# A change to a kernel

A Trainium2 kernel in raw Bass. Each change is traced through the code before it is run; then its result is given, and at the end why.

## The inputs

From the reference program:

~~~python
D_MODEL = 1024
BATCH = 1
SEQ = 512
DEPTH = 2
DEC_BATCH = 8
DEC_SEQ = 4
PAST_LEN = 2048
PAGE_SIZE = 128
F32 = jnp.float32
BRANCH_WIDTH = D_MODEL // 2
N_BRANCH = 4
A_HEAD_DIM = 64
A_HEADS = BRANCH_WIDTH // A_HEAD_DIM
A_KV_HEADS = A_HEADS // 2
IDX_HEADS = 8
IDX_DIM = 64
TOPK_MAX = 256
Q_BLOCK = 128
R_HEADS = 4
R_DK = BRANCH_WIDTH // R_HEADS
R_DV = BRANCH_WIDTH // R_HEADS
R_CHUNK = 128
ROPE_BASE = 10000.0
H_HEADS = 4
H_DK = 128
H_DV = BRANCH_WIDTH // H_HEADS
H_CHUNK = 64
MIN_FORGET = 1e-30
M_HEAD_DIM = 64
M_HEADS = BRANCH_WIDTH // M_HEAD_DIM
M_INNER = M_HEADS * M_HEAD_DIM
M_GROUPS = 2
M_STATE = 128
M_CONV = 4
M_CHUNK = 128
M_CONV_DIM = M_INNER + 2 * M_GROUPS * M_STATE
D_FF = -(-8 * D_MODEL // (3 * 256)) * 256
RMS_EPS = 1e-6
GN_EPS = 1e-6
MASK_VALUE = -1e30
SPLIT_POINTS = tuple(sum(SPLIT_SIZES[:i + 1]) for i in range(len(SPLIT_SIZES) - 1))
D_IN = sum(SPLIT_SIZES)
kernel_name = 'hybrid_dsa_retnet_hgrn2_mamba2_step'
~~~

The reference program's inputs, by name, type and shape:

~~~text
x_prompt: float32 [1, 512, 1024]
x_sample: float32 [8, 4, 1024]
cache_k: float32 [2, 160, 128, 4, 64]
cache_v: float32 [2, 160, 128, 4, 64]
cache_kidx: float32 [2, 160, 128, 64]
state_ret: float32 [2, 8, 4, 128, 128]
state_hgrn: float32 [2, 8, 4, 128, 128]
state_ssm: float32 [2, 8, 8, 64, 128]
state_conv: float32 [2, 8, 3, 1024]
page_table: int32 [8, 16]
norm1_g: float32 [2, 1024]
w_in: float32 [2, 1024, 11344]
q_norm_g: float32 [2, 64]
k_norm_g: float32 [2, 64]
lb_param: float32 [2, 512]
hgrn_norm_g: float32 [2, 128]
A_log: float32 [2, 8]
dt_bias: float32 [2, 8]
D_skip: float32 [2, 8]
conv_w: float32 [2, 4, 1024]
conv_b: float32 [2, 1024]
ssm_norm_g: float32 [2, 512]
w_branch: float32 [2, 4, 512, 1024]
w_out: float32 [2, 1024, 1024]
norm2_g: float32 [2, 1024]
w_gu: float32 [2, 1024, 5632]
w_down: float32 [2, 2816, 1024]
~~~

## The kernel

This version passes the check below. Parts that the changes do not touch are left out, as marked.

~~~python
from contextlib import ExitStack
import numpy as np
import concourse.bass as bass
from concourse import mybir
ALU = mybir.AluOpType
ACT = mybir.ActivationFunctionType
F32 = mybir.dt.float32
I32 = mybir.dt.int32
AX = mybir.AxisListType.X
P = 128
DM = 1024
SEQ = 512
# ... lines 13 to 15 left out
NS = NB * TS
NT = SEQ // P
T = SEQ + NS
# ... lines 19 to 112 left out
def trunk(nc, inp, out):
    es = ExitStack()
    with es:
        sems, stage_sems, stage_stack = {}, {}, [None]
        def S(name):
            if name in LAYER_SEMS:
                if name not in sems:
                    sems[name] = es.enter_context(nc.semaphore(name))
                return sems[name]
            if name not in stage_sems:
                stage_sems[name] = stage_stack[0].enter_context(nc.semaphore(name))
            return stage_sems[name]
        def part(run, *args):
            with ExitStack() as stack:
                stage_stack[0] = stack
                run(*args)
                with nc.Block() as block:
                    @block.sync
                    def _(sp):
                        for sem in stage_sems.values():
                            sp.sem_clear(sem)
# ... lines 134 to 136 left out
        def bc(ap, axis, n):
            u = ap.unsqueeze(axis)
            shape = list(u.shape)
            shape[axis] = n
            return u.broadcast_to(shape)
# ... lines 142 to 156 left out
        ps = [es.enter_context(nc.psum_tensor(f"ps{i}", [P, 512], F32)) for i in range(8)]
        xT = xT_[:, :].rearrange("p (c t) -> p c t", c=KC)
        hT = hT_[:, :].rearrange("p (c t) -> p c t", c=KC)
        brT = brT_[:, :].rearrange("p (c t) -> p c t", c=16)
        slot = [ring_[:, i * 4096:(i + 1) * 4096] for i in range(2)]
        def K(name):
            return cst[:, C[name][0]:C[name][0] + C[name][1]]
        ident, ones, tri, after = K("ident"), K("ones"), K("tri"), K("after")
# ... lines 165 to 173 left out
            def take(self, *dims):
                n = int(np.prod(dims))
                a = self.t[:, self.at:self.at + n]
                self.at += n
                assert self.end is None or self.at <= self.end, self.at
                if len(dims) == 1:
                    return a
                names = "abcd"[:len(dims)]
                return a.rearrange(f"p ({' '.join(names)}) -> p {' '.join(names)}",
                                   **{x: d for x, d in zip(names, dims)})
# ... lines 184 to 190 left out
        class Chain:
            def __init__(self, name):
                self.sem, self.n = S(name), 0
            def link(self, eng, ins):
                ins.then_inc(self.sem, 1)
                self.n += 1
                eng.wait_ge(self.sem, self.n)
# ... lines 198 to 255 left out
        table = []
        END = {}
        for name, _, _ in jobs:
            if name[:2] in ("gu", "dn"):
                continue
            if name[:2] in ("ga", "wb", "wo", "iq", "xb", "c0"):
                by = "dve" if name[:2] in ("wb", "wo") else "act"
                table += [(name, False, dc * P, half, 4 if name[:2] == "wb" else KC, by) for dc in range(4) for half in range(2)]
# ... lines 264 to 269 stand in the diff
        def spilled_by(name, w):
            n = sum(2 if row[0] == "c1" else 1 for row in table[:END[name]] if row[0] not in ("aq", "akv", "iq", "ikiw"))
            return 16 * len(range(w, n, 4))
        def in_strips(k):
            name, natural, at, _, _, _ = table[k]
            return natural and at == NT and jobs[J[name]][2] == 512
        def taken_by(k):
            return "taken_" + table[k][5], sum(1 for row in table[:k + 1] if row[5] == table[k][5])
        def product(pe, k, c):
            name, natural, at, half, kn, _ = table[k]
            j = J[name]
            if c == 0:
                if k == 0 or table[k - 1][0] != name:
# ... lines 283 to 294 stand in the diff
                if in_strips(k):
                    for x in range(4):
                        mm = pe.matmul(bank[x * NS:x * NS + NS, 0:P], hT[:, c, t0:t0 + m], slot3(j)[:, c, x * P:x * P + P],
                                       start=(c == 0), stop=(c == kn - 1))
                else:
                    mm = pe.matmul(bank[0:m, 0:w], hT[:, c, t0:t0 + m], slot3(j)[:, c, 0:w], start=(c == 0), stop=(c == kn - 1))
            else:
                if name[:2] == "wb":
                    src = brT[:, 4 * jobs[j][1][0] + c, half * HALF:half * HALF + HALF]
# ... lines 304 to 307 left out
                mm = pe.matmul(bank[:, 0:HALF], slot3(j)[:, c, at:at + P], src, start=(c == 0), stop=(c == kn - 1))
# ... lines 309 to 311 left out
        def take_act(act, k):
            name, natural, at, half, _, by = table[k]
# ... lines 314 to 320 stand in the diff
            if name == "aq" and in_strips(k):
                for x in range(4):
                    ins = act.activation(keep_at["qn"][0:m, at, x * P:x * P + P], bank[x * NS:x * NS + NS, 0:P], ACT.Copy)
            elif name == "akv" and in_strips(k):
                for x in range(4):
                    dst = keep_at["kn" if x < 2 else "vn"][0:m, at, x % 2 * P:x % 2 * P + P]
                    ins = act.activation(dst, bank[x * NS:x * NS + NS, 0:P], ACT.Copy)
            elif name == "aq":
                ins = act.activation(keep_at["qn"][0:m, at, :], bank[0:m, :], ACT.Copy)
            elif name == "akv":
                act.activation(keep_at["kn"][0:m, at, :], bank[0:m, 0:256], ACT.Copy)
                ins = act.activation(keep_at["vn"][0:m, at, :], bank[0:m, 256:512], ACT.Copy)
            elif name == "iq":
                ins = act.activation(keep_at["iqT"][:, at // P, t], bank[:, 0:HALF], ACT.Copy)
            elif name == "ikiw":
                for u in range(2):
                    act.activation(keep_at["ikd"][0:m, at, u, :], bank[0:m, 0:64], ACT.Copy)
                ins = act.activation(keep_at["iwn"][0:m, at, :], bank[0:m, 64:72], ACT.Copy, scale=8 ** -0.5)
            elif name[:4] == "gate":
                dst = gates[int(name[5])]
                if name == "gate01" and at == 0 and half == 0:
                    act.wait_ge(S("x_saved"), 16)
                ins = act.activation(dst[:, at // P, t], bank[:, 0:HALF], ACT.Copy)
# ... lines 344 to 349 left out
            else:
# ... lines 351 to 353 left out
                st = stage[:, i * 512:i * 512 + 512]
# ... lines 355 to 364 left out
                else:
                    row = 8 if name == "z" else int(name[1]) + (4 if name[0] == "c" else 0)
# ... lines 367 to 370 left out
                    else:
                        ins = act.activation(st[0:m, :], bank[0:m, :], fn)
                        dst, src = (spill[row, t0:t0 + m, :], st[0:m, :])
                spills[0] += 1
                if name == "c1":
# ... lines 376 to 379 left out
                    if in_strips(k):
                        ins = act.activation(st2[:, 0:P], bank[:, 0:P], ACT.Sigmoid, scale=-1.0)
                        dst2, src2 = (spill[4, t0:t0 + m, :].rearrange("t (x n) -> x t n", x=4), st2[:, 0:P])
                    else:
                        ins = act.activation(st2[0:m, :], bank[0:m, :], ACT.Sigmoid, scale=-1.0)
                        dst2, src2 = (spill[4, t0:t0 + m, :], st2[0:m, :])
                    spills[0] += 1
                ins.then_inc(S("taken_act"), 1)
                act.wait_ge(S("taken_act"), taken_by(k)[1])
# ... lines 389 to 394 left out
        def take_dve(dve, k):
            name, natural, at, half, _, by = table[k]
# ... lines 397 to 403 stand in the diff
                dve.wait_ge(S("taken_act"), taken_by(END[f"gate{n}{db}"] - 1)[1])
                gate = gates[db][:, at // P, t]
                dst = mg[:, db * 4 + at // P, t]
                if n == 0:
                    dve.tensor_tensor(dst, bank[:, 0:HALF], gate, ALU.mult).then_inc(S("taken_dve"), 1)
                else:
                    tm = merge_tmp[:, k % 2, :]
                    dve.tensor_tensor(tm, bank[:, 0:HALF], gate, ALU.mult).then_inc(S("taken_dve"), 1)
                    dve.wait_ge(S("taken_dve"), taken_by(k)[1])
# ... lines 413 to 415 left out
            elif name[:2] == "wo":
                dst = xT[:, jobs[J[name]][1] * 4 + at // P, t]
                if name == "wo0" and at == 0 and half == 0:
                    dve.wait_ge(S("x_left_back"), 16)
                if name == "wo1" and at == 0 and half == 0:
                    dve.wait_ge(S("x_back"), 16)
                dve.tensor_tensor(dst, dst, bank[:, 0:HALF], ALU.add).then_inc(S("taken_dve"), 1)
        done = {"pe": 0, "act": 0, "dve": 0}
        def fill_to(who, eng, upto):
            if who == "pe":
                for x in range(done["pe"], upto):
                    k = max(i for i in range(len(table)) if starts[i] <= x)
# ... lines 428 to 432 left out
        def take_to(who, eng, upto):
            for k in range(done[who], upto):
                if who == "act" and table[k][0][:4] == "gate" and table[k][5] == "act":
                    last = [i for i in range(k) if table[i][5] == "dve" and
                            table[i][0][3:] == table[k][0][5:]]
                    if last:
                        eng.wait_ge(S("taken_dve"), taken_by(last[-1])[1])
# ... lines 440 to 462 left out
        def prologue():
            ar = Arena(arena, 0, AN)
            xnat = ar.take(5, DM)
            with nc.Block() as block:
# ... lines 467 to 489 left out
                def _(act):
# ... lines 491 to 495 left out
                    act.activation(lbt[:, :], lbt[:, :], ACT.Exp).then_inc(S("lb_exp"), 1)
# ... lines 497 to 538 left out
        def rms_act(act):
# ... lines 540 to 543 left out
            act.activation(rstd, rstd, ACT.Exp, scale=-0.5).then_inc(S("rstd_ready"), 1)
        def load_params(sp, l):
# ... lines 546 to 548 left out
            def row(name):
# ... lines 550 to 557 left out
            for dst, name in ((gq, "q_norm_g"), (gk, "k_norm_g"), (ghg, "hgrn_norm_g"), (dtb, "dt_bias"),
                              (alog, "A_log"), (dskip, "D_skip"), (gssm, "ssm_norm_g")):
                sp.dma_start(dst, row(name)).then_inc(S("params_in"), 16)
        def stage_a(l):
# ... lines 562 to 607 left out
            with nc.Block() as block:
                @block.vector
                def _(dve):
                    for a, nh, ss, g, sem in ((qn, 8, ssq, gq, "q"), (kn, 4, ssk, gk, "k")):
                        a2 = a.rearrange("p t (h d) -> p (t h) d", d=64)
                        t2 = tmp.rearrange("p t n -> p (t n)")[:, 0:5 * nh * 64].rearrange("p (g d) -> p g d", d=64)
                        vch.link(dve, dve.tensor_tensor(t2, a2, a2, ALU.mult))
                        dve.tensor_reduce(ss, t2, AX, ALU.add).then_inc(S("qk_sq"), 1)
                        dve.wait_ge(S("qk_rstd"), 1 if sem == "q" else 2)
                        vch.link(dve, dve.tensor_tensor(a2, a2, bc(ss, 2, 64), ALU.mult))
                        dve.tensor_tensor(a2, a2, bc(g, 1, 5 * nh), ALU.mult).then_inc(S(sem + "_normed"), 1)
# ... lines 619 to 623 left out
                def _(act):
                    for i, ss in enumerate((ssq, ssk)):
                        act.wait_ge(S("qk_sq"), i + 1)
                        ach.link(act, act.activation(ss, ss, ACT.Ln, bias=eps, scale=1.0 / 64))
                        act.activation(ss, ss, ACT.Exp, scale=-0.5).then_inc(S("qk_rstd"), 1)
# ... lines 629 to 692 left out
            with nc.Block() as block:
# ... lines 694 to 756 left out
                def _(act):
                    for i in range(NT):
# ... lines 759 to 783 left out
                        act.activation(brT[:, 0:4, i * P:i * P + P], ps[5][:, :].rearrange("p (c t) -> p c t", c=4), ACT.Copy).then_inc(S("att_turn_taken"), 1)
# ... lines 785 to 831 left out
        def stage_a_sample(l, idx_at, keep, vn, kTs, iwn, qT, ikT, iqT):
# ... lines 833 to 856 left out
            def gather(pool, dst, name, b, c, sem):
                src = inp[name].rearrange("l n (k x) g d -> (l n k) (x g d)" if name != "cache_kidx" else "l n (k x) d -> (l n k) (x d)", x=4)
                at = bass.IndirectOffsetOnAxis(ap=rows_at[:, b * 4 + c:b * 4 + c + 1], axis=0)
                pool.indirect_dma_start(dst, None, src, at, bounds_check=n_rows - 1).then_inc(S(sem), 16)
# ... lines 861 to 866 left out
            with nc.Block() as block:
# ... lines 868 to 899 left out
                def _(pe):
# ... lines 901 to 974 left out
                    for u in range(10):
# ... lines 976 to 979 left out
                        pe.matmul(ps[4 + u % 2][:, 0:w], K("rep")[0:NS, g * P:g * P + P], score[0:NS, c * 512:c * 512 + w]).then_inc(S("bias_spread"), 1)
# ... lines 981 to 1017 left out
                def _(act):
# ... lines 1019 to 1049 left out
                    for g in range(2):
                        act.wait_ge(S("smax_ready"), g + 1)
                        act.activation(St[:, g, :], St[:, g, :], ACT.Exp, bias=mx[:, g:g + 1], accum_out=sm[:, g:g + 1]).then_inc(S("sexp_ready"), 1)
# ... lines 1053 to 1072 left out
                def _(dve):
# ... lines 1074 to 1102 left out
                    dve.tensor_tensor(score[0:NS, PAST:LK], score[0:NS, PAST:LK], K("neg_s")[0:NS], ALU.add).then_inc(S("bias_ready"), 1)
# ... lines 1104 to 1125 left out
        def stage_retention(l):
# ... lines 1127 to 1132 left out
            t1, t2 = ar.take(512), ar.take(512)
# ... lines 1134 to 1140 left out
            share = Share("wb01", [6] + [1] * 25)
            job0 = J["wb01"] - 1
            with nc.Block() as block:
                @block.tensor
                def _(pe):
                    def turn(i):
                        m = tiles[i][1]
                        pe.wait_ge(S("b_qk_ready"), i + 1)
                        for bank, src in ((ps[0], qr), (ps[1], kr)):
                            for h in range(4):
                                mm = pe.transpose(bank[:, h * m:h * m + m], src[0:m, h * P:h * P + P], ident[0:m, 0:m])
                        mm.then_inc(S("b_turned"), 1)
                    share.point("pe", pe)
                    turn(0)
                    for i, (t0, m) in enumerate(tiles):
# ... lines 1156 to 1161 stand in the diff
                        share.point("pe", pe)
                        pe.wait_ge(S("b_weights"), i + 1)
                        if last:
# ... lines 1165 to 1186 left out
                                        pe.wait_ge(S("b_state_new"), n - 1)
                                    pe.matmul(ps[n % 2][:, :], kd[i % 2][0:NS, h * P:h * P + P],
                                              Vx[0:NS, half * 4:half * 4 + 4, :].rearrange("p b e -> p (b e)")).then_inc(S("b_state_add"), 1)
# ... lines 1190 to 1199 stand in the diff
                @block.scalar
                def _(act):
                    def take_turned(i):
# ... lines 1203 to 1209 left out
                    for i, (t0, m) in enumerate(tiles):
# ... lines 1211 to 1214 left out
                        share.point("act", act)
                        act.wait_ge(S("b_sq"), i + 1)
                        ach.link(act, act.activation(sm[0:m, 1, :], sm[0:m, 1, :], ACT.Ln, bias=eps[0:m], scale=1.0 / P))
# ... lines 1218 to 1224 stand in the diff
                def _(dve):
                    hv = lambda a, m: a[0:m, :].rearrange("p (h d) -> p h d", h=4)
                    L = vch.link
                    def rotate(i):
# ... lines 1229 to 1231 left out
                        cs = bc(K("cos").rearrange("p (t f) -> p t f", t=5)[0:m, i, :], 1, 4)
                        sn = bc(K("sin").rearrange("p (t f) -> p t f", t=5)[0:m, i, :], 1, 4)
# ... lines 1234 to 1243 left out
                        L(dve, dve.tensor_tensor(hv(qr, m), hv(qr, m), bc(K("rq_s" if last else "rq")[0:m], 2, P), ALU.mult))
                        dve.tensor_tensor(hv(kd[i % 2], m), hv(kr, m), bc(K("rk_s" if last else "rk")[0:m], 2, P), ALU.mult).then_inc(S("b_qk_ready"), 1)
                    share.point("dve", dve)
                    rotate(0)
                    for i, (t0, m) in enumerate(tiles):
# ... lines 1249 to 1251 left out
                        dve.tensor_tensor(A[0:m, 0:4 * m], ps[2][0:m, 0:4 * m], K("rdec_s" if last else "rdec")[0:m], ALU.mult).then_inc(S("b_weights"), 1)
                        share.point("dve", dve)
                        if last:
                            dve.wait_ge(S("b_turn_taken"), i + 1)
                            msk = K("qmask").rearrange("p (b t) -> p b t", b=NB)
                            for h in range(4):
                                if h >= 1:
                                    dve.wait_ge(S("b_q_mask_used"), h)
                                dve.tensor_tensor(qm, bc(qT[:, h * NS:h * NS + NS], 1, NB), msk, ALU.mult).then_inc(S("b_q_masked"), 1)
                            for h in range(4):
                                if h >= 1:
                                    dve.wait_ge(S("b_state_add"), 2 * h)
                                dve.tensor_tensor(Vx[0:NS], bc(v(4)[0:NS, h * P:h * P + P], 1, NB), bc(K("seqhot")[0:NS], 2, P), ALU.mult).then_inc(S("b_v_masked"), 1)
                                for half in range(2):
# ... lines 1266 to 1269 left out
                                    st = S0[:, half * 4:half * 4 + 4, h, :]
# ... lines 1271 to 1297 left out
                        dve.tensor_tensor(t2[0:m, :], t2[0:m, :], g(i)[0:m, :], ALU.mult).then_inc(S("b_y"), 1)
# ... lines 1299 to 1302 left out
                def _(sp):
                    for w in range(4):
                        sp.wait_ge(S(f"spilled{w}"), spilled_by("r3", w))
                    for i, (t0, m) in enumerate(tiles):
                        if i >= 2:
                            sp.wait_ge(S("b_y"), i - 1)
                        sp.dma_start(inputs[0:m, i % 2], spill[0:4, t0:t0 + m, :].rearrange("j t n -> t j n")).then_inc(S(f"b_tile_in{i % 2}"), 16)
# ... lines 1310 to 1326 left out
        def stage_hgrn(l):
# ... lines 1328 to 1339 left out
            st = Arena(stage, 0, 4 * 512)
# ... lines 1341 to 1362 left out
            with nc.Block() as block:
                @block.gpsimd
                def _(pool):
                    pool.memset(A, 0.0).then_inc(S("c_A_zero"), 1)
                    for i in range(4):
# ... lines 1368 to 1370 left out
                        pool.tensor_tensor(g4, g4, bc(ghg, 1, 4), ALU.mult).then_inc(S("c_gain"), 1)
# ... lines 1372 to 1376 left out
                    for half in range(2):
                        for h in range(4):
                            s0 = S0[:, half * 4:half * 4 + 4, h, :]
                            pool.tensor_tensor(s0, s0, bc(dec[:, half * 4:half * 4 + 4, h], 2, P), ALU.mult).then_inc(S("c_state_decayed"), 1)
                @block.tensor
                def _(pe):
                    def start_tile(i):
# ... lines 1384 to 1392 left out
                        pe.matmul(ps[5][:, :], after, sf(i)).then_inc(S("c_aft"), 1)
# ... lines 1394 to 1401 left out
                    def products(i, hp):
# ... lines 1403 to 1406 left out
                        t0 = i * P
                        for hh in range(2):
                            h = 2 * hp + hh
                            x = E[hp][:, hh]
                            for s in range(6):
                                bank = ps[1] if s < 4 else ps[2]
# ... lines 1413 to 1436 left out
                    def start_rows():
# ... lines 1438 to 1440 left out
                        pe.transpose(ps[5][:, P:2 * P], k_ht, ident).then_inc(S("c_k_turned"), 1)
# ... lines 1442 to 1508 left out
                    pe.transpose(ps[0][:, 0:P], ys, ident).then_inc(S("c_y_turned"), 1)
# ... lines 1510 to 1513 left out
                def _(act):
# ... lines 1515 to 1519 left out
                    def take_start(i):
# ... lines 1521 to 1527 left out
                        act.activation(kd[i % 2], ps[5][:, :], ACT.Exp).then_inc(S("c_kexp"), 1)
                    def decays(i, h):
# ... lines 1530 to 1533 left out
                        for half in range(2):
                            act.wait_ge(S("c_z"), 2 * (4 * i + h) + half + 1)
                            act.activation(E[hp][:, h % 2, 4 * half:4 * half + 4].rearrange("p s t -> p (s t)"), ps[(0, 5)[half]][:, :], ACT.Exp).then_inc(S("c_e"), 1)
# ... lines 1537 to 1545 left out
                    for i in range(4):
# ... lines 1547 to 1557 left out
                        else:
# ... lines 1559 to 1562 left out
                            act.activation(kds, ps[5][:, 0:P], ACT.Exp).then_inc(S("c_kexp"), 1)
                            act.wait_ge(S("c_z"), 33)
                            act.wait_ge(S("c_x"), 8)
                            act.activation(Es, ps[0][:, 0:416], ACT.Exp).then_inc(S("c_es"), 1)
# ... lines 1567 to 1575 left out
                        act.activation(sm[:, 1, :], sm[:, 1, :], ACT.Exp, scale=-0.5, bias=K("lns")).then_inc(S("c_rstd"), 1)
# ... lines 1577 to 1581 left out
                        act.activation(brT[:, 8:12, i * P:i * P + P], ps[2][:, :].rearrange("p (h t) -> p h t", h=4), ACT.Copy).then_inc(S("c_y_taken"), 1)
# ... lines 1583 to 1589 left out
                    act.activation(sm[:, 1, 0:1], sm[:, 1, 0:1], ACT.Exp, scale=-0.5, bias=K("lns")).then_inc(S("c_rstd"), 1)
                    share.point("act", act)
                    act.wait_ge(S("c_y_turned"), 5)
                    act.activation(brT[:, 8:12, SEQ:T], ps[0][:, 0:P].rearrange("p (h t) -> p h t", h=4), ACT.Copy).then_inc(S("c_y_taken"), 1)
# ... lines 1594 to 1597 left out
                def _(dve):
# ... lines 1599 to 1646 left out
                    for i in range(4):
                        forget(i + 1)
                        if i == 3:
                            for h in range(4):
                                row = k_ht[h * NS:h * NS + NS]
# ... lines 1652 to 1711 left out
                    dve.tensor_tensor(qm.rearrange("p b (h t) -> p b h t", h=4), bc(QDs, 1, NB), bc(msk, 2, 4), ALU.mult).then_inc(S("c_q_masked"), 1)
# ... lines 1713 to 1718 left out
                    dve.tensor_tensor(Vx, bc(v_ht, 1, NB), bc(K("hsel"), 2, P), ALU.mult).then_inc(S("c_v_spread"), 1)
# ... lines 1720 to 1734 left out
                def _(sp):
# ... lines 1736 to 1749 left out
                    for n, row in ((0, 4), (1, 7), (2, 6)):
                        for h in range(4):
                            sp.dma_start(s_in[h * NS:h * NS + NS, 0, n * P:n * P + P], spill[row, SEQ:T, h * P:h * P + P]).then_inc(S("c_rows_in"), 16)
# ... lines 1753 to 1757 left out
        def stage_ssm(l):
# ... lines 1759 to 1761 left out
            xc = ar.take(8, T)
# ... lines 1763 to 1773 left out
            ea = ar.take(8)
            share = Share("wb20", [4] + [1] * 8)
            with nc.Block() as block:
# ... lines 1777 to 1781 left out
                def _(dve):
                    L = vch.link
                    share.point("dve", dve)
                    dve.wait_ge(S("conv_in_taken"), 1)
                    dve.wait_ge(S("d_in"), 16 * 5)
                    L(dve, dve.tensor_copy(raws[:, :, :, 3:7], xs_in.rearrange("p c (b t) -> p c b t", b=NB)))
                    dve.tensor_copy(tail.rearrange("p c (b j) -> p c b j", b=NB), raws[:, :, :, 4:7]).then_inc(S("tail_ready"), 1)
                    L(dve, dve.tensor_tensor(ut, dt, bc(dtb, 1, 5), ALU.add))
                    L(dve, dve.tensor_scalar(au, ut, -1.0, None, ALU.mult))
# ... lines 1791 to 1797 stand in the diff
                        ap_, as_ = acc[:, c % 2, :], accs[:, c % 2, :].rearrange("p (b t) -> p b t", b=NB)
                        dve.tensor_scalar(ap_, raw[:, c, 0:SEQ], cw[:, 0, c:c + 1], cb[:, c:c + 1], ALU.mult, ALU.add)
                        L(dve, dve.tensor_scalar(as_, raws[:, c, :, 0:4], cw[:, 0, c:c + 1], cb[:, c:c + 1], ALU.mult, ALU.add))
# ... lines 1801 to 1809 left out
                def _(act):
# ... lines 1811 to 1814 left out
                    ins.then_inc(S("conv_in_taken"), 1)
                    act.preload_act_table_set(LN_EXP)
                    act.wait_ge(S("dt_abs"), 1)
                    act.activation(ea, alog, ACT.Exp)
                    ach.link(act, act.activation(au, au, ACT.Exp, scale=-1.0))
                    act.activation(au, au, ACT.Ln, bias=ones[:, 0:1]).then_inc(S("dt_log"), 1)
                    for c in range(8):
# ... lines 1822 to 1824 left out
                        act.activation(xc[:, c, 0:SEQ], acc[:, c % 2, :], ACT.Silu)
                        act.activation(xc[:, c, SEQ:T], accs[:, c % 2, :], ACT.Silu).then_inc(S("conv_taken"), 1)
# ... lines 1827 to 1834 left out
                def _(pe):
                    share.point("pe", pe)
                    pe.wait_ge(S("conv_in"), 16)
                    for c in range(8):
                        mm = pe.transpose(ps[4][:, c * 24:c * 24 + 24], cst_in[0:24, c * P:c * P + P], ident[0:24, 0:24])
                    mm.then_inc(S("conv_in_turned"), 1)
# ... lines 1841 to 1846 stand in the diff
                        at = c % 4 * P
                        pe.transpose(ps[c // 4][0:3, at:at + P], raw[:, c, SEQ:SEQ + 3], ident)
                        mm = pe.transpose(ps[2 + c // 4][0:24, at:at + P], tail[:, c, :], ident)
                    mm.then_inc(S("conv_state_turned"), 1)
                @block.sync
                def _(sp):
# ... lines 1853 to 1865 left out
                    stream(sp, J["wb21"] + 1, l)
# ... lines 1867 to 1871 left out
            h0 = Arena(brT_, 0, 8 * T).take(NB, 4, P)
            AW, W = ar.take(8 * P), ar.take(8 * P)
# ... lines 1874 to 1880 stand in the diff
            t = xw
            hs = (W[:, 0:512], AW[:, 0:512])
# ... lines 1883 to 1888 left out
            share = Share("wb21", [1, 4] + [2, 2, 2, 2, 1] * 5)
            job0 = J["wb21"] - 1
            with nc.Block() as block:
                @block.sync
                def _(sp):
                    for i, (t0, m) in enumerate(tiles):
                        if i >= 2:
                            sp.wait_ge(S("d_y"), i - 1)
                        sp.dma_start(z[0:m, i % 2, :], spill[8, t0:t0 + m, :]).then_inc(S(f"z_in{i % 2}"), 16)
# ... lines 1898 to 1902 left out
                    sp.wait_ge(S("ssm_new"), 8)
                    sp.dma_start(out["ssm_sample"][lay].rearrange("o b (q x) p s -> (x p) (o b q) s", x=2), h0.rearrange("p b q s -> p (b q) s")).then_inc(S("ssm_stored"), 16)
                    sp.wait_ge(S("ssm_prompt_ready"), 1)
                    sp.dma_start(out["ssm_prompt"][lay].rearrange("o b (q x) p s -> (x p) (o b q) s", x=2), hp.rearrange("p (q s) -> p q s", q=4)).then_inc(S("ssm_stored"), 16)
                @block.tensor
# ... lines 1908 to 1934 stand in the diff
                        mm.then_inc(S("d_seg_sums"), 1)
                        share.point("pe", pe)
# ... lines 1937 to 1942 left out
                        if not last:
                            for gg in range(2):
                                if i > 0:
                                    pe.matmul(ps[3][0:m, gg * 256:gg * 256 + 256], xc[:, 6 + gg, t0:t0 + m], hp[:, gg * 256:gg * 256 + 256])
                                mm = pe.matmul(ps[4][:, gg * 256:gg * 256 + 256], Bn[0:m, gg * P:gg * P + P], xw[0:m, gg * 256:gg * 256 + 256])
                            mm.then_inc(S("d_out"), 1)
                            front(i + 1)
                        else:
                            mm.then_inc(S("d_out"), 1)
                            pe.wait_ge(S("ssm_in"), 64)
                            def turn_state(b):
                                if b >= 2:
                                    pe.wait_ge(S("hs_taken"), b - 1)
                                for qq in range(4):
                                    mm = pe.transpose(ps[1 + b % 2 * 3][:, qq * P:qq * P + P], h0[:, b, qq, :], ident)
# ... lines 1958 to 1969 left out
                            for qq in range(4):
                                mm = pe.matmul(ps[1][:, qq * NB:qq * NB + NB], y[0:NS, qq * P:qq * P + P], K("seqhot")[0:NS])
                            mm.then_inc(S("ssm_decay_sums"), 1)
                            for n in range(8):
                                qq, half = n // 2, n % 2
# ... lines 1975 to 1981 stand in the diff
                        pe.wait_ge(S("d_y"), i + 1)
                        for c in range(4):
                            mm = pe.transpose(ps[5][:, c * m:c * m + m], y[0:m, c * P:c * P + P], ident[0:m, 0:m])
                        mm.then_inc(S("d_y_turned"), 1)
                        share.point("pe", pe)
                        if i == 3:
                            for qq in range(4):
                                mm = pe.transpose(ps[4][:, qq * P:qq * P + P], hp[:, qq * P:qq * P + P], ident)
                            mm.then_inc(S("hp_turned"), 1)
                    share.end("pe", pe)
                @block.scalar
# ... lines 1993 to 2004 stand in the diff
                    for i, (t0, m) in enumerate(tiles):
                        last = i == 4
                        act.wait_ge(S("d_seg_sums"), i + 1)
                        for half in range(2):
                            ins = act.activation(W[0:m, half * 4 * m:half * 4 * m + 4 * m], ps[3 + half][0:m, 0:4 * m], ACT.Exp)
# ... lines 2010 to 2012 left out
                        if last:
# ... lines 2014 to 2020 left out
                            act.activation(dec.rearrange("p q b -> p (q b)"), ps[1][:, 0:32], ACT.Exp).then_inc(S("ssm_decays"), 1)
# ... lines 2022 to 2026 left out
                        act.activation(ss[0:m, :], ss[0:m, :], ACT.Exp, scale=-0.5).then_inc(S("d_rstd"), 1)
# ... lines 2028 to 2031 left out
                        act.activation(brT[:, 12:16, t0:t0 + m], ps[5][:, 0:4 * m].rearrange("p (c t) -> p c t", c=4), ACT.Copy).then_inc(S("d_y_taken"), 1)
# ... lines 2033 to 2038 left out
                def _(dve):
# ... lines 2040 to 2042 left out
                    def segments(i):
                        m = tiles[i][1]
                        aft = K("after_s")[0:NS] if i == 4 else after
                        dve.tensor_tensor(AW[0:m, 0:8 * m].rearrange("p (h n) -> p h n", h=8), bc(aft, 1, 8), bc(a[0:m, i, :], 2, m), ALU.mult).then_inc(S("d_segs"), 1)
                    share.point("dve", dve)
                    segments(0)
                    share.point("dve", dve)
# ... lines 2050 to 2058 stand in the diff
                        dve.wait_ge(S("d_seg_exp"), i + 1)
                        L(dve, dve.tensor_tensor(v3(t_x, m, 8), v3(xn, m, 8), bc(dt[0:m, i, :], 2, 64), ALU.mult))
                        dve.tensor_tensor(W[0:m, 0:8 * m].rearrange("p (g h n) -> p g h n", g=2, h=4), W[0:m, 0:8 * m].rearrange("p (g h n) -> p g h n", g=2, h=4),
                                          bc(y[0:m, 0:2 * m].rearrange("p (g n) -> p g n", g=2), 2, 4), ALU.mult).then_inc(S("d_weights"), 1)
# ... lines 2063 to 2065 left out
                        if last:
                            msk = K("qmask").rearrange("p (b t) -> p b t", b=NB)
                            dve.tensor_copy(v3(y, NS, 8), bc(a[0:NS, 4, :], 2, 64)).then_inc(S("a_spread"), 1)
                            for gg in range(2):
                                ins = dve.tensor_tensor(CM[:, gg], bc(xc[:, 6 + gg, SEQ:T], 1, NB), msk, ALU.mult)
# ... lines 2071 to 2073 left out
                            for n in range(8):
                                qq, half = n // 2, n % 2
                                if n % 4 == 0:
                                    if n:
                                        dve.wait_ge(S("ssm_add"), 4)
                                    dve.tensor_tensor(Bx[0:NS], bc(Bn[0:NS, qq // 2 * P:qq // 2 * P + P], 1, NB), bc(K("seqhot")[0:NS], 2, P), ALU.mult).then_inc(S("b_masked"), 1)
# ... lines 2080 to 2086 stand in the diff
                                L(dve, dve.tensor_copy(hp[:, :], ps[4][:, :]))
                            else:
                                L(dve, dve.tensor_tensor(v3(hp, P, 8), v3(hp, P, 8), bc(ec[:, 2, :], 2, 64), ALU.mult))
                                L(dve, dve.tensor_tensor(hp[:, :], hp[:, :], ps[4][:, :], ALU.add))
                        dve.wait_ge(S(f"z_in{i % 2}"), 16 * (i // 2 + 1))
                        L(dve, dve.tensor_tensor(v3(t, m, 8), v3(xn, m, 8), bc(dskip[0:m, :], 2, 64), ALU.mult))
                        L(dve, dve.tensor_tensor(t[0:m, :], t[0:m, :], ps[5][0:m, :], ALU.add))
                        if i > 0:
                            L(dve, dve.tensor_tensor(v3(y, m, 8), ps[3][0:m, :].rearrange("p (k d) -> p k d", k=8), bc(ec[0:m, 0, :], 2, 64), ALU.mult))
# ... lines 2096 to 2104 left out
                        L(dve, dve.tensor_tensor(v3(y, m, 2), v3(y, m, 2), bc(ss[0:m, :], 2, 256), ALU.mult))
# ... lines 2106 to 2109 left out
        def stage_merge(l):
            with nc.Block() as block:
                @block.sync
                def _(sp):
                    stream(sp, J["wo0"] + 1, l)
                    sp.wait_ge(S("taken_dve"), taken_by(END["wb31"] - 1)[1])
# ... lines 2116 to 2127 left out
        def stage_ff(l):
# ... lines 2129 to 2141 left out
            order, free, bank_of, freed_by = {}, [(0, 0)] * 8, {}, {}
# ... lines 2143 to 2157 left out
            def bank(n, p):
# ... lines 2159 to 2180 left out
            with nc.Block() as block:
# ... lines 2182 to 2185 left out
                def _(pe):
                    rms_pe(pe)
                    for n, p in order:
# ... lines 2189 to 2191 left out
                        r11, r12, r21, r22, t1, t2, t4 = right(n)
# ... lines 2193 to 2213 left out
                def _(act):
                    rms_act(act)
                    def copy_p1(n):
# ... lines 2217 to 2221 left out
                        act.activation(part_of[n % 2][0], bank(n, 1), ACT.Copy).then_inc(S("p1_copied"), 1)
# ... lines 2223 to 2235 left out
                def _(dve):
# ... lines 2237 to 2248 left out
                    def right_sums(n, step):
                        r11, r12, r21, r22, t1, t2, t4 = right(n)
# ... lines 2251 to 2326 left out
        def epilogue():
            ar = Arena(arena, 0, AN)
            yn = ar.take(5, DM)
            with nc.Block() as block:
                @block.tensor
                def _(pe):
                    for u in range(10):
                        i, half = u // 2, u % 2
                        t0, m = tiles[i]
# ... lines 2336 to 2374 left out
~~~

## The check

Each version is built for the chip and then run in the instruction-level simulator with its race detector on. The run must end, and the outputs must be finite and agree with the reference within bounds. A version can fail by a data race, a semaphore race, a deadlock, NaN or inf, wrong values, a read of memory that it has not written, or a refusal by the build. The simulator fills memory that was never written with NaN and refuses most reads of bytes that still belong to an earlier tile.

## Change 1, to the kernel above

~~~diff
--- before.py
+++ after.py
@@ -264,6 +264,19 @@
             else:
                 table += [(name, True, tt, 0, KC, "act") for tt in range(5)]
             END[name] = len(table)
+        spare = {"aq": range(2, 8), "akv": range(2, 8), "iq": range(2, 8), "ikiw": range(2, 8), "r0": (5, 6, 7)}
+        for name in ("gate00", "gate01", "wb00", "gate10", "wb01", "gate21", "wb20"):
+            spare[name] = (5, 6, 7)
+        for name in ("gate30", "wb21"):
+            spare[name] = (2, 6, 7)
+        for name in ("gate31", "wb30", "wb31", "wo0", "wo1"):
+            spare[name] = range(8)
+        bank_of, bank_before, last_use = [], [], [-1] * 8
+        for k, row in enumerate(table):
+            b = min(spare.get(row[0], (6, 7)), key=lambda i: last_use[i])
+            bank_of.append(b)
+            bank_before.append(last_use[b])
+            last_use[b] = k
         starts = [0]
         for row in table:
             starts.append(starts[-1] + row[4])
@@ -283,12 +296,12 @@
                     arrived(pe, j)
                     if name == "wo0":
                         pe.wait_ge(S("merged"), 48)
-                if k >= 2:
-                    sem, n = taken_by(k - 2)
+                if bank_before[k] >= 0:
+                    sem, n = taken_by(bank_before[k])
                     pe.wait_ge(S(sem), n)
             if k == 0:
                 pe.wait_ge(S("h_ready"), c + 1)
-            bank = ps[6 + k % 2]
+            bank = ps[bank_of[k]]
             if natural:
                 t0, m = tiles[at]
                 w = jobs[j][2]
@@ -314,7 +327,7 @@
             if by != "act":
                 return
             act.wait_ge(S("proj_ready"), k + 1)
-            bank = ps[6 + k % 2]
+            bank = ps[bank_of[k]]
             t = slice(half * HALF, half * HALF + HALF)
             if natural:
                 t0, m = tiles[at]
@@ -397,7 +410,7 @@
             if by != "dve":
                 return
             dve.wait_ge(S("proj_ready"), k + 1)
-            bank = ps[6 + k % 2]
+            bank = ps[bank_of[k]]
             t = slice(half * HALF, half * HALF + HALF)
             if name[:2] == "wb":
                 n, db = jobs[J[name]][1]
@@ -1156,6 +1169,8 @@
                         last = i == 4
                         share.point("pe", pe)
                         pe.wait_ge(S("b_turn_taken"), i + 1)
+                        if i:
+                            pe.wait_ge(S("b_y_taken"), i)
                         for h in range(4):
                             mm = pe.matmul(ps[2][0:m, h * m:h * m + m], kT[:, h * m:h * m + m], qT[:, h * m:h * m + m])
                         mm.then_inc(S("b_scores"), 1)
@@ -1190,10 +1205,8 @@
                         share.point("pe", pe)
                         share.point("pe", pe)
                         pe.wait_ge(S("b_y"), i + 1)
-                        if i >= 1:
-                            pe.wait_ge(S("b_y_taken"), i)
                         for h in range(4):
-                            mm = pe.transpose(ps[5][:, h * m:h * m + m], t2[0:m, h * P:h * P + P], ident[0:m, 0:m])
+                            mm = pe.transpose(ps[2][:, h * m:h * m + m], t2[0:m, h * P:h * P + P], ident[0:m, 0:m])
                         mm.then_inc(S("b_y_turned"), 1)
                         share.point("pe", pe)
                     share.end("pe", pe)
@@ -1218,7 +1231,7 @@
                         act.activation(sm[0:m, 1, :], sm[0:m, 1, :], ACT.Exp, scale=-0.5).then_inc(S("b_rstd"), 1)
                         share.point("act", act)
                         act.wait_ge(S("b_y_turned"), i + 1)
-                        act.activation(brT[:, 4:8, t0:t0 + m], ps[5][:, 0:4 * m].rearrange("p (h t) -> p h t", h=4), ACT.Copy).then_inc(S("b_y_taken"), 1)
+                        act.activation(brT[:, 4:8, t0:t0 + m], ps[2][:, 0:4 * m].rearrange("p (h t) -> p h t", h=4), ACT.Copy).then_inc(S("b_y_taken"), 1)
                         share.point("act", act)
                     share.end("act", act)
                 @block.vector
@@ -1791,7 +1804,7 @@
                     dve.tensor_tensor(au, au, ut, ALU.max).then_inc(S("dt_abs"), 1)
                     dve.wait_ge(S("dt_log"), 1)
                     L(dve, dve.scalar_tensor_tensor(dt, ut, 0.0, au, ALU.max, ALU.add))
-                    dve.scalar_tensor_tensor(a, dt, -1.0, bc(ea, 1, 5), ALU.mult, ALU.mult)
+                    dve.scalar_tensor_tensor(a, dt, -1.0, bc(ea, 1, 5), ALU.mult, ALU.mult).then_inc(S("a_ready"), 1)
                     for c in range(8):
                         if c >= 2:
                             dve.wait_ge(S("conv_taken"), c - 1)
@@ -1841,6 +1854,13 @@
                     for c in range(8):
                         share.point("pe", pe)
                     share.end("pe", pe)
+                    pe.wait_ge(S("conv_in_taken"), 1)
+                    pe.wait_ge(S("a_ready"), 1)
+                    for i in range(4):
+                        for n, w in enumerate((tri, after, ones)):
+                            pe.matmul(ps[4][:, 256 + i * 24 + n * 8:256 + i * 24 + n * 8 + 8], w, a[:, i, :])
+                    for n, w in enumerate((K("tri_s"), K("after_s"))):
+                        pe.matmul(ps[4][0:NS, 352 + n * 8:352 + n * 8 + 8], w[0:NS], a[0:NS, 4, :])
                     pe.wait_ge(S("tail_ready"), 1)
                     pe.wait_ge(S("d_in"), 16 * 5)
                     for c in range(8):
@@ -1874,7 +1894,7 @@
             xn2, xw, hp, y = ar.take(2, 512), ar.take(512), ar.take(512), ar.take(512)
             t_x = AW[:, 512:1024]
             Bn2 = ar.take(2, 256)
-            ec2 = ar.take(2, 3, 8)
+            ecs = ar.take(5, 3, 8)
             wt = ar.take(8)
             ss = ar.take(2)
             dec = ar.take(4, NB)
@@ -1908,27 +1928,24 @@
                 def _(pe):
                     def front(i):
                         t0, m = tiles[i]
-                        triu, aft = (K("tri_s")[0:NS], K("after_s")[0:NS]) if i == 4 else (tri, after)
                         for c in range(4):
                             pe.transpose(ps[0][0:m, c * P:c * P + P], xc[:, c, t0:t0 + m], ident)
                         for c in range(2):
                             pe.transpose(ps[1][0:m, c * P:c * P + P], xc[:, 4 + c, t0:t0 + m], ident)
                         for c in range(2):
-                            pe.matmul(ps[2][0:m, c * m:c * m + m], xc[:, 4 + c, t0:t0 + m], xc[:, 6 + c, t0:t0 + m])
-                        pe.matmul(ps[2][0:m, 256:264], triu, a[0:m, i, :])
-                        mm = pe.matmul(ps[2][0:m, 264:272], aft, a[0:m, i, :])
-                        if i < 4:
-                            mm = pe.matmul(ps[2][:, 272:280], ones, a[:, i, :])
+                            mm = pe.matmul(ps[1][0:m, 256 + c * m:256 + c * m + m], xc[:, 4 + c, t0:t0 + m], xc[:, 6 + c, t0:t0 + m])
                         mm.then_inc(S("d_turned"), 1)
                     front(0)
                     share.point("pe", pe)
                     share.point("pe", pe)
                     for i, (t0, m) in enumerate(tiles):
-                        xn, Bn, ec = xn2[:, i % 2], Bn2[:, i % 2], ec2[:, i % 2]
+                        Bn = Bn2[:, i % 2]
                         last = i == 4
                         triu, aft = (K("tri_s")[0:NS], K("after_s")[0:NS]) if last else (tri, after)
                         if last:
                             pe.wait_ge(S("ssm_prompt_ready"), 1)
+                        if i == 0:
+                            pe.wait_ge(S("d_decays"), 1)
                         pe.wait_ge(S("d_segs"), i + 1)
                         for h in range(8):
                             mm = pe.matmul(ps[3 + h // 4][0:m, h % 4 * m:h % 4 * m + m], AW[0:m, h * m:h * m + m], triu)
@@ -1975,7 +1992,7 @@
                                 pe.wait_ge(S("b_masked"), qq // 2 + 1)
                                 if n >= 2:
                                     pe.wait_ge(S("ssm_new"), n - 1)
-                                pe.matmul(ps[(4, 2)[n % 2]][:, :], xw[0:NS, qq * P:qq * P + P],
+                                pe.matmul(ps[(4, 0)[n % 2]][:, :], xw[0:NS, qq * P:qq * P + P],
                                           Bx[0:NS, half * 4:half * 4 + 4, :].rearrange("p b s -> p (b s)")).then_inc(S("ssm_add"), 1)
                         share.point("pe", pe)
                         share.point("pe", pe)
@@ -1993,12 +2010,12 @@
                 def _(act):
                     def take_front(i):
                         m = tiles[i][1]
-                        k = 2 if i == 4 else 3
                         act.wait_ge(S("d_turned"), i + 1)
                         act.activation(xn2[0:m, i % 2, :], ps[0][0:m, :], ACT.Copy)
-                        act.activation(Bn2[0:m, i % 2, :], ps[1][0:m, 0:256], ACT.Copy)
-                        act.activation(ec2[0:m, i % 2, 0:k, :], ps[2][0:m, 256:256 + 8 * k].rearrange("p (k h) -> p k h", k=k), ACT.Exp).then_inc(S("d_taken"), 1)
+                        act.activation(Bn2[0:m, i % 2, :], ps[1][0:m, 0:256], ACT.Copy).then_inc(S("d_taken"), 1)
                     act.preload_act_table_set(LN_EXP)
+                    act.activation(ecs[:, 0:4].rearrange("p i k h -> p (i k h)"), ps[4][:, 256:352], ACT.Exp)
+                    act.activation(ecs[0:NS, 4, 0:2].rearrange("p k h -> p (k h)"), ps[4][0:NS, 352:368], ACT.Exp).then_inc(S("d_decays"), 1)
                     share.point("act", act)
                     take_front(0)
                     share.point("act", act)
@@ -2050,9 +2067,9 @@
                     for i, (t0, m) in enumerate(tiles):
                         last = i == 4
                         triu = K("tri_s")[0:NS] if last else tri
-                        xn, Bn, ec = xn2[:, i % 2], Bn2[:, i % 2], ec2[:, i % 2]
+                        xn, Bn, ec = xn2[:, i % 2], Bn2[:, i % 2], ecs[:, i]
                         dve.wait_ge(S("d_taken"), i + 1)
-                        cbm = ps[2][0:m, 0:2 * m].rearrange("p (g n) -> p g n", g=2)
+                        cbm = ps[1][0:m, 256:256 + 2 * m].rearrange("p (g n) -> p g n", g=2)
                         L(dve, dve.tensor_tensor(v3(y, m, 1)[:, 0, 0:2 * m].rearrange("p (g n) -> p g n", g=2), cbm, bc(triu, 1, 2), ALU.mult))
                         L(dve, dve.tensor_tensor(wt[0:m, :], ec[0:m, 1, :], dt[0:m, i, :], ALU.mult))
                         L(dve, dve.tensor_tensor(v3(xw, m, 8), v3(xn, m, 8), bc(wt[0:m, :], 2, 64), ALU.mult))
@@ -2080,7 +2097,7 @@
                                 dve.wait_ge(S("ssm_add"), n + 1)
                                 st = h0[:, half * 4:half * 4 + 4, qq, :]
                                 L(dve, dve.tensor_tensor(st, st, bc(dec[:, qq, half * 4:half * 4 + 4], 2, P), ALU.mult))
-                                dve.tensor_tensor(st, st, ps[(4, 2)[n % 2]][:, :].rearrange("p (b s) -> p b s", b=4), ALU.add).then_inc(S("ssm_new"), 1)
+                                dve.tensor_tensor(st, st, ps[(4, 0)[n % 2]][:, :].rearrange("p (b s) -> p b s", b=4), ALU.add).then_inc(S("ssm_new"), 1)
                             dve.wait_ge(S("ssm_new"), 8)
                         else:
                             if i == 0:
~~~

### Trace

1. The hunks, in order.
 - A `spare` map and the lists `bank_of`, `bank_before` and `last_use` replace the fixed bank `6 + k % 2` for table rows.
 - `product`, `take_act` and `take_dve` use `ps[bank_of[k]]`. The PE waits on the take of `bank_before[k]`.
 - Retention: y transposes move from ps[5] to ps[2]. The `b_y_taken` wait moves to before the scores.
 - Conv block: new semaphore `a_ready`; 14 new PE matmuls into ps[4] columns 256:368.
 - SSM tiles: `ec2` (2,3,8) becomes `ecs` (5,3,8). The C·B products move from ps[2] to ps[1] 256:512, and the decay sums leave `front`. New semaphore `d_decays`. The state adds use banks (4, 0) instead of (4, 2).

2. Bank choice. Each row takes, from its set, the bank with the oldest use. In set (6, 7), after 6 at k-2 and 7 at k-1, row k takes 6 with `bank_before` k-2, as before. The question is whether a set change can give k-1. Every set has at least two banks, whose last uses are distinct or -1, so the minimum is at most k-2. Example: rows k-3, k-2, k-1 on 6, 5, 7, then set (6, 7): row k takes 6 (k-3) and row k+1 takes 7 (k-1, which is two back). The PE therefore never waits for a later take than it did before, so no new cycle arises here.

3. The count waited for. `taken_by(bank_before[k])` gives the semaphore of the engine that took that row and its rank on that engine. Takes run in row order on each engine, so the value covers that row. Using the same function in `product` for any earlier row is sound. A value of -1 skips the wait; that happens on a bank's first table use in the layer, as k < 2 did.

4. Which stage runs which row. `Share("wb01", ...)` is in retention, `Share("wb20", ...)` in the conv block, `Share("wb21", ...)` in the tile block. The sets fit: gate00 to wb01 get (5,6,7) where retention has given up ps[5]; gate21 and wb20 get (5,6,7) in conv; gate30 and wb21 get (2,6,7) where the tile block has given up ps[2]; the rest get all eight in the merge. The job order is left out. So are the blocks in which aq to ikiw and r0 run, so what else holds banks 2 to 5 there is not printed.

5. Conv banks. The printed PE code writes ps[4] (columns 0:192) and, in the last loop, ps[0] to ps[3]. ps[5] is free for the rows. Nothing in that block's PE list touches 5.

6. Retention ps[2]. Tile 0: scores into ps[2], DVE reads them into `A` with `b_weights`, later `b_y`. PE waits `b_y >= 1`, so that read is over, then transposes into ps[2]; act copies and raises `b_y_taken` to 1. Tile 1: PE waits `b_y_taken >= 1` before scores. Tile 4: waits 4. No score overwrites an uncopied y. Is there a cycle? Act's copy for tile i-1 needs `b_y_turned = i`, issued before PE reaches tile i, and it precedes act's loop pass for tile i. The wait closes.

7. Conv matmuls. Act's read of ps[4] ends with `conv_in_taken`; PE waits for 1 before writing 256:368 of the same bank. `a` is written by the DVE instruction that now carries `a_ready`; PE waits for it. DVE reaches that line through `dt_abs` and `dt_log`, which act serves without any later PE work. PE's share points precede the wait. Columns: tile 3, n = 2 ends at 256+72+16+8 = 352; the sample pair ends at 368. Tile 4 uses only `a[0:NS, 4, :]` with `w[0:NS]`, the operands the old `front` used. Without `start` these are single products like their neighbours; nothing accumulates in that bank.

8. Reading the decays. Act's two Exps come first in the next block. Their input was written by PE in the preceding Block, the same boundary that `xc` crosses before `front(0)`. 96 columns in (i, k, h) order match the writes at 24·i + 8·n; 16 columns match tile 4. `ecs[:, 4, 2]` is never written; its only printed read, `ec[:, 2, :]`, is in the branch for tiles other than 4.
 - The first overwrite of ps[4] is the segment sums at i = 0; `pe.wait_ge(S("d_decays"), 1)` stands before it.
 - DVE's first read of `ec` follows `d_taken >= 1`, whose increment is later on act, a strict FIFO engine by the Trainium skill's page on TensorE; the old code published three activations with one increment likewise.

9. ps[1] shared by B transposes and C·B. Columns for m = 128: 256 to 384 and 384 to 512, so the bank is exactly full. Act reads 0:256, then `d_taken`; DVE reads 256: only after that wait, so the two engines do not meet in one bank, the collision that the Trainium skill's PSUM page warns of. Does `front(i + 1)` overwrite before DVE's read ends? It follows the tile's output products, which consume `W` after `d_weights`; DVE links the `cbm` read before that increment. PE's wait line is among those left out, but the old ps[2] depended on the same order. In tile 4, `turn_state` and the decay sums write ps[1] after the same point.

10. ps[0] in the state adds. In tile 4 it last held the transposes, copied before `d_taken = 5`, thus before `d_weights`. n = 1 writes ps[0]; DVE reads after `ssm_add >= 2`; n = 3 waits `ssm_new >= 2`. n = 7 waits 6. Both sides say (4, 0).

11. Names and space. PE loses `xn` and `ec`; the printed PE lines use neither. `ecs` adds 72 floats, 288 bytes per partition; the arena total cannot be formed, but growth is small.

12. Running ahead on rows. `merge_tmp[:, k % 2]` and `gates` are guarded by DVE links and by the explicit `taken_dve` wait in `take_to`, not by the bank wait, so more banks do not loosen them.

13. Weighing. No fault appears in the printed lines. The riskiest new access is the segment sums over ps[4], which holds the precomputed decays; `pe.wait_ge(S("d_decays"), 1)` closes it. What remains is the unprinted bank use in the attention stage and the arena's end. The forecast is a pass.

Verdict before the run: it passes the check (chance of passing: 80 in 100).

### Result

The version passed the check. It also gave the right result on a Trainium2 chip.

## Why change 1 passed

A near version failed with a data race:

~~~text
PsumBankConflict: PSUM bank conflict (core 0): DVE READ(ps5) and the earlier PE WRITE(ps5) both use PSUM bank 5, partitions 0-31, and nothing orders them: the earlier instruction is PE instruction #3365 and engine DVE is only synchronized with PE instructions through #3353.
Prior Instruction I-8730 :  PE Matmult out=[dt.float32@ps5_set+88:[[512, 128], [1, 8]]] in=[dt.float32@arena_set+64:[[17840, 128], [1, 8]], dt.float32@cst_set+128:[[3747, 128], [1, 128]]] start_tensor_calc=True stop_tensor_calc=True tile_size=(128, 128) tile_position=(0, 0) 
[cut]
~~~

From that version to this one:

~~~diff
--- before.py
+++ after.py
@@ -1859,7 +1859,7 @@
                     for i in range(4):
                         for n, w in enumerate((tri, after, ones)):
-                            pe.matmul(ps[5][:, i * 24 + n * 8:i * 24 + n * 8 + 8], w, a[:, i, :])
+                            pe.matmul(ps[4][:, 256 + i * 24 + n * 8:256 + i * 24 + n * 8 + 8], w, a[:, i, :])
                     for n, w in enumerate((K("tri_s"), K("after_s"))):
-                        pe.matmul(ps[5][0:NS, 96 + n * 8:96 + n * 8 + 8], w[0:NS], a[0:NS, 4, :])
+                        pe.matmul(ps[4][0:NS, 352 + n * 8:352 + n * 8 + 8], w[0:NS], a[0:NS, 4, :])
                     pe.wait_ge(S("tail_ready"), 1)
                     pe.wait_ge(S("d_in"), 16 * 5)
@@ -1945,4 +1945,6 @@
                         if last:
                             pe.wait_ge(S("ssm_prompt_ready"), 1)
+                        if i == 0:
+                            pe.wait_ge(S("d_decays"), 1)
                         pe.wait_ge(S("d_segs"), i + 1)
                         for h in range(8):
@@ -2013,6 +2015,6 @@
                         act.activation(Bn2[0:m, i % 2, :], ps[1][0:m, 0:256], ACT.Copy).then_inc(S("d_taken"), 1)
                     act.preload_act_table_set(LN_EXP)
-                    act.activation(ecs[:, 0:4].rearrange("p i k h -> p (i k h)"), ps[5][:, 0:96], ACT.Exp)
-                    act.activation(ecs[0:NS, 4, 0:2].rearrange("p k h -> p (k h)"), ps[5][0:NS, 96:112], ACT.Exp)
+                    act.activation(ecs[:, 0:4].rearrange("p i k h -> p (i k h)"), ps[4][:, 256:352], ACT.Exp)
+                    act.activation(ecs[0:NS, 4, 0:2].rearrange("p k h -> p (k h)"), ps[4][0:NS, 352:368], ACT.Exp).then_inc(S("d_decays"), 1)
                     share.point("act", act)
                     take_front(0)
~~~

The easiest place to break was the bank for the decay sums, written by the PE after `share.end("pe", pe)` in the conv block. In the near version these went to `ps[5]`. But the new `spare` map lets `wb20` rows use `(5, 6, 7)`, and the DVE takes those rows. The body of `share.end` is left out; it presumably issues the remaining products, and no printed line makes the PE wait there for the takes.

The message fits. The write at `ps5_set+88` is i = 3, n = 2 (72 + 16), the twelfth decay matmul. DVE is ordered only through #3353, and 3365 - 12 = 3353, the PE instruction just before the twelve. The DVE read is likely a `wb20` take; the message does not print it.

The passing version writes `ps[4]` columns 256:368. No conv row set contains bank 4, and `pe.wait_ge(S("conv_in_taken"), 1)` orders the writes after the conv-state copy.

That move needs one more guard: segment sums for h = 4 to 7 overwrite `ps[4]`. `pe.wait_ge(S("d_decays"), 1)` holds them until both Exps have read it. A version without that wait is not run.

The deciding rule is in the message: two engines on one PSUM bank and partitions need an order. The PSUM skill page says the same of bank × quadrant. The chip result given was also right.

The trace in hindsight. Steps 7 and 8 traced the two orders that bank 4 needs: `conv_in_taken` before the writes to `ps[4]`, `d_decays` before the segment sums. Step 5 noted that the rows use bank 5, but no step asked which bank the decay sums had to avoid, which is the fault of the near version.

Step 4 is false in "the rest get all eight in the merge": rows outside the map get `(6, 7)` by `spare.get(row[0], (6, 7))`; only `gate31`, `wb30`, `wb31`, `wo0` and `wo1` get `range(8)`.

Step 9 rested on the left-out PE wait before the output products, step 4 on the job order, step 13 on the attention banks and arena end. The pass settles these doubts for the simulated run.

To carry over. When a rotating bank set is widened and other products move in the same change, check each moved product against the sets of rows whose takes may still be pending in that block, and then against the next writer of its new bank.
